# A change to a kernel

A Trainium2 kernel in raw Bass. Each change is traced through the code before it is run; then its result is given, and at the end why.

## The inputs

From the reference program:

~~~python
D_MODEL = 2048
BATCH = 1
SEQ = 256
DEPTH = 1
GRID_W = 64
CTX_LEN = 256
F32 = jnp.float32
HY_WIDTH = D_MODEL
HY_ORDER = 2
HY_SHORT = 3
HY_BANDS = 16
HY_EMB = 2 * HY_BANDS + 1
HY_FFN = 64
HY_MIN_DECAY = math.log(1e-2) / 1.5
HY_MAX_DECAY = math.log(1e-2) / 0.3
SSD_INNER = 2 * D_MODEL
SSD_HEAD_DIM = 64
SSD_HEADS = SSD_INNER // SSD_HEAD_DIM
SSD_STATE = 128
SSD_GROUPS = 8
SSD_HPG = SSD_HEADS // SSD_GROUPS
SSD_CONV = 3
SSD_CHUNK = 128
SSD_CONV_DIM = SSD_INNER + 2 * SSD_GROUPS * SSD_STATE
OFF_X = HY_ORDER * HY_WIDTH + HY_WIDTH
OFF_B = OFF_X + SSD_INNER
OFF_C = OFF_B + SSD_GROUPS * SSD_STATE
OFF_DT = OFF_C + SSD_GROUPS * SSD_STATE
OFF_Z = OFF_DT + 2 * SSD_HEADS
OFF_GATE = OFF_Z + SSD_INNER
N_COLS = OFF_GATE + 2 * D_MODEL
PEER_HEADS = 8
PEER_NKEYS = 128
PEER_EXPERTS = PEER_NKEYS * PEER_NKEYS
PEER_TOPK = 16
PEER_DKEY = 256
PEER_BLOCK = 128
DEEPNORM_ALPHA = (2.0 * DEPTH) ** 0.25
DEEPNORM_BETA = (8.0 * DEPTH) ** -0.25
~~~

The reference program's inputs, by name, type and shape:

~~~text
x: float32 [1, 256, 2048]
c: float32 [1, 2048]
ctx: float32 [1, 256, 2048]
c_ctx: float32 [2048]
ada_w: float32 [1, 2048, 12288]
ada_b: float32 [1, 12288]
w_in: float32 [1, 2048, 20608]
hy_conv_w: float32 [1, 3, 6144]
hy_conv_b: float32 [1, 6144]
hy_ffn_w1: float32 [1, 33, 64]
hy_ffn_b1: float32 [1, 64]
hy_freq1: float32 [1, 64]
hy_ffn_w2: float32 [1, 64, 64]
hy_ffn_b2: float32 [1, 64]
hy_freq2: float32 [1, 64]
hy_ffn_w3: float32 [1, 64, 4096]
hy_skip: float32 [1, 2, 2048]
ssd_conv_w: float32 [1, 3, 6144]
ssd_conv_b: float32 [1, 6144]
ssd_a_log: float32 [1, 2, 64]
ssd_dt_bias: float32 [1, 2, 64]
ssd_d: float32 [1, 2, 64]
ssd_norm_w: float32 [1, 4096]
w_branch_hy: float32 [1, 2048, 2048]
w_branch_ssd: float32 [1, 4096, 2048]
w_out: float32 [1, 2048, 2048]
ln1_g: float32 [1, 2048]
ln1_b: float32 [1, 2048]
peer_wq: float32 [1, 2048, 2048]
peer_subkeys: float32 [1, 8, 2, 128, 128]
peer_u: float32 [1, 16384, 2048]
peer_v: float32 [1, 16384, 2048]
ln2_g: float32 [1, 2048]
ln2_b: float32 [1, 2048]
~~~

## The kernel

This version passes the check below. Parts that the changes do not touch are left out, as marked.

~~~python
from contextlib import ExitStack
import numpy as np
import concourse.bass as bass
from concourse import mybir
ALU = mybir.AluOpType
ACT = mybir.ActivationFunctionType
AX = mybir.AxisListType.X
F32 = mybir.dt.float32
U32 = mybir.dt.uint32
P = 128
D = 2048
T = 256
TT = T // P
KT = D // P
GROUPS = 8
HPG = 8
# ... lines 17 to 19 left out
NMAIN = P
NDFT = 3 * P
HALF = P // 2
CH = 512
NCHUNK = D // CH
ORDER = 2
PH, NKEY, TOPK = 8, 128, 16
ALPHA = 2.0 ** 0.25
RING = 4
# ... lines 29 to 45 left out
SLOTS = 4
# ... lines 47 to 49 left out
class Count:
    def __init__(self, sem):
        self.sem, self.base, self.k, self.per, self.it = sem, 0, 0, 0, None
    def enter(self, it, per, start=0):
        self.base += self.k - start * per
        self.k, self.it, self.per = 0, it, per
# ... lines 56 to 58 left out
        self.k, self.it = 0, None
    def now(self):
        return self.base + self.k if self.it is None else self.it * self.per + (self.base + self.k)
    def inc(self, ins):
        ins.then_inc(self.sem, 1)
        self.k += 1
        return self.now()
def span(lo, n):
    return slice(lo, lo + n) if isinstance(lo, int) else bass.ds(lo, n)
# ... lines 68 to 76 left out
def await_tile(pe, m, start, k, per=0, it=None):
    slot = (start + k) % RING
    full = 16 * ((start + k) // RING + 1)
# ... lines 80 to 91 left out
def block_a(nc, m, d):
    with ExitStack() as ctx:
        def sb(name, shape, dt=F32):
            return ctx.enter_context(nc.sbuf_tensor(name, shape, dt))
        m.spent = []
        def sem(name):
            handle = ctx.enter_context(nc.semaphore(name))
            m.spent.append(handle.num)
            return handle
        ps = m.ps
# ... lines 102 to 116 left out
        h2 = sb("h2", [P, T])
# ... lines 118 to 130 left out
        first = sem("first_small_loaded")
# ... lines 132 to 155 left out
        st = sem("dve_step")
# ... lines 157 to 162 left out
        SLOTS = ORDER * NCHUNK
# ... lines 164 to 168 left out
        with nc.Block() as block:
# ... lines 170 to 263 left out
            def _(v):
                c = Count(st)
                def sine_argument(n, src, bias, freq):
                    arg, k = harg[0:n, :], hk[0:n, :]
# ... lines 268 to 277 left out
                def normalise_x(n):
                    rows = range(TT * n, TT * n + TT)
# ... lines 280 to 302 left out
                def modulation(s):
                    lo = KT * (s % 2) + 4 * (s // 2)
                    v.wait_ge(ada_pe, s + 1)
                    cols = ps[:, MISC, 8 * s:8 * s + 8].rearrange("p (a b) -> p a b", b=2)
# ... lines 307 to 352 left out
            def _(pe):
# ... lines 354 to 366 left out
                def filter_rows(s):
# ... lines 368 to 373 left out
                    for t in range(TT):
                        rows = slice(64 * t, 64 * t + 64)
# ... lines 376 to 444 left out
def block_b(nc, m, d):
    with ExitStack() as ctx:
        def sb(name, shape, dt=F32):
            return ctx.enter_context(nc.sbuf_tensor(name, shape, dt))
        def sem(name):
            return ctx.enter_context(nc.semaphore(name))
        ps = m.ps
# ... lines 452 to 475 left out
        rows = sb("rows", [P, 2, HPG, 3 * P])
# ... lines 477 to 479 left out
        wend, after, ones_t = (chain[:, T * n:T * n + T] for n in range(12, 15))
# ... lines 481 to 533 left out
        st = sem("b_dve_step")
        with nc.Block() as block:
            @block.sync
            def _(sp):
# ... lines 538 to 542 left out
                def load_rows(g):
                    for r in range(2):
                        sp.dma_start(rows[:, r].rearrange("p (o h) n -> p o (h n)", o=1),
                                     d.cum_rows.rearrange("(r g h) n -> r g (h n)", r=2, h=HPG)[r, span(g, 1), :]
                                     .unsqueeze(0).to_broadcast([P, 1, HPG * 3 * P])).then_inc(rows_in, 16)
# ... lines 548 to 568 left out
            def _(pool):
                with pool.Fori(0, GROUPS) as g:
                    pool.wait_ge(decays, g + 1)
                    pool.wait_ge(w_ready, g)
                    for t in range(TT):
                        if t:
                            pool.wait_ge(pstep, 6 * g + 3)
                        for r, mask, dst in ((0, m.mask_f, dd[:, t]), (1, m.mask_b, dtmp[:])):
                            nc.gpsimd.tensor_tensor(dst, mask[:].unsqueeze(1).to_broadcast([P, HPG, P]),
                                                    dtg[:, t, r, :].unsqueeze(2).to_broadcast([P, HPG, P]), ALU.mult).then_inc(pstep, 1)
# ... lines 579 to 581 left out
                    for r in range(2):
                        pool.wait_ge(erow, 4 * g + 2 * r + 2)
                        nc.gpsimd.tensor_tensor(rows[:, r, :, 0:T], rows[:, r, :, 0:T],
                                                cT[:].unsqueeze(1).to_broadcast([P, HPG, T]), ALU.mult).then_inc(ce, 1)
            @block.scalar
            def _(act):
                def middle(g, k, ci, dst, n):
                    act.wait_ge(m.w_used, GROUP_TILES * g + (START_B + k + 1))
                    nc.scalar.activation(dst, ps[:, k % 4, 0:n], ACT.Identity, bias=tap[:, ci, 3:4],
                                         scale=tap[:, ci, 1:2]).then_inc(mid, 1)
# ... lines 592 to 613 left out
                nc.scalar.activation(du, du, ACT.Exp, scale=-1.0).then_inc(dt_act, 1)
# ... lines 615 to 617 left out
                nc.scalar.activation(wend, after, ACT.Exp).then_inc(dt_act, 1)
                act.dma_start(d.cum_rows, cum[:, 0:3 * P]).then_inc(dt_st, 16)
                def group(g, last):
# ... lines 621 to 645 left out
                    for t in range(TT):
                        dia = slice(t * P, (t + 1) * P)
                        nc.scalar.activation(w[:, :, t, dia], w[:, :, t, dia], ACT.Exp).then_inc(off_a, 1)
                    act.wait_ge(off_a, 3 * g + 3)
                    for r in range(2):
                        first, second = slice(r * P, r * P + P), slice((1 - r) * P, (1 - r) * P + P)
                        nc.scalar.activation(rows[:, r, :, first], rows[:, r, :, first], ACT.Exp).then_inc(erow, 1)
                        nc.scalar.activation(rows[:, r, :, second], rows[:, r, :, 2 * P:3 * P], ACT.Exp).then_inc(erow, 1)
# ... lines 654 to 700 left out
            def _(v):
# ... lines 702 to 723 left out
                def split(a):
# ... lines 725 to 777 left out
                def group(g, head, last):
# ... lines 779 to 803 left out
                    nc.vector.tensor_copy(dtg[:], split(m.dtT)[:, :, :, lo]).then_inc(decays, 1)
                    v.wait_ge(decays, g + 1)
                    for t in range(TT):
                        v.wait_ge(t_pe, 5 * g + 2 + t)
                        for r in range(2):
                            nc.vector.tensor_tensor(
                                xw[:, t, r, :].rearrange("p (h n) -> p h n", n=HEAD), ps[:, 4, :].rearrange("p (h n) -> p h n", n=HEAD),
                                wc[:, t, r, :].unsqueeze(2).to_broadcast([P, HPG, HEAD]), ALU.mult).then_inc(xw_v, 1)
                    v.wait_ge(rows_in, 32 * g + 32)
                    v.wait_ge(y_mm, XTILES * g)
                    for t in range(TT):
                        dia = slice(t * P, (t + 1) * P)
# ... lines 816 to 819 left out
                    for t in range(TT):
                        dia = slice(t * P, (t + 1) * P)
# ... lines 822 to 837 left out
                    for t in range(TT):
                        dia = slice(t * P, (t + 1) * P)
# ... lines 840 to 845 left out
                    for t in range(TT):
                        dia = slice(t * P, (t + 1) * P)
# ... lines 848 to 859 left out
                    nc.vector.tensor_reduce(sqs[:], sq[:].rearrange("p a b -> p b a"), AX, ALU.add).then_inc(sq_v, 1)
# ... lines 861 to 863 left out
                    def gate_columns():
                        v.wait_ge(ada_pe, g + 1)
                        nc.vector.tensor_tensor(m.modc[:, span(ADA_PER_GROUP * g + ADA_FIRST, ADA_PER_GROUP), 0], ps[:, 5, 0:ADA_PER_GROUP],
                                                m.adab[:, span(ADA_PER_GROUP * g + ADA_FIRST, ADA_PER_GROUP)], ALU.add).then_inc(ada_v, 1)
# ... lines 868 to 887 left out
            def _(pe):
# ... lines 889 to 905 left out
                def turn_decays():
# ... lines 907 to 912 left out
                    nc.tensor.transpose(ps[:, 7, 2 * P:3 * P], turn_rest, m.ident[:]).then_inc(dt_tr, 1)
# ... lines 914 to 986 left out
def block_c(nc, m, d):
    with ExitStack() as ctx:
        def sb(name, shape, dt=F32):
            return ctx.enter_context(nc.sbuf_tensor(name, shape, dt))
        def sem(name):
            return ctx.enter_context(nc.semaphore(name))
        ps = m.ps
        CT = CH // P
# ... lines 995 to 1025 left out
        with nc.Block() as block:
# ... lines 1027 to 1062 left out
            def _(pool):
                with pool.Fori(0, NCHUNK) as c:
                    for o in range(ORDER):
                        pool.wait_ge(mul, 6 * c + 3 * o + 1)
                        pool.wait_ge(inv_pe, 4 * c + 2 * o)
                        nc.gpsimd.tensor_tensor(yf[:, 0, :], pa[:, 0, :], pa[:, 1, :], ALU.subtract).then_inc(yf_p, 1)
# ... lines 1069 to 1095 left out
            def _(v):
                with v.Fori(0, NCHUNK) as c:
                    def fold(late, early):
                        nc.vector.tensor_tensor(eo[:, 0, :], late, early, ALU.add).then_inc(fold_v, 1)
                        nc.vector.tensor_tensor(eo[:, 1, :], late, early, ALU.subtract).then_inc(fold_v, 1)
                    def unfold(dst, o):
# ... lines 1102 to 1104 left out
                        nc.vector.tensor_tensor(dst[:, 1, :], even[:], ps[:, 3, :], ALU.subtract).then_inc(open_v, 1)
# ... lines 1106 to 1134 left out
                    for t in range(TT):
# ... lines 1136 to 1139 left out
                        cols = slice(t * P, (t + 1) * P)
                        for g in range(2):
                            last = nc.vector.tensor_tensor(m.yhy[:, bass.ds(CT * c + 2 * g, 2), cols], half[:, g], u[:, g, 4:6, cols], ALU.mult)
                        last.then_inc(out_v, 1)
            @block.tensor
            def _(pe):
                with pe.Fori(0, NCHUNK) as c:
# ... lines 1147 to 1155 left out
                    def turn(first):
                        for t in range(TT):
                            for i in range(CT):
                                rows = u[:, i // 2, first + i % 2, P:T] if t else ur[:, i // 2, first + i % 2, :]
# ... lines 1160 to 1202 left out
def block_d(nc, m, d):
    with ExitStack() as ctx:
        def sb(name, shape, dt=F32):
            return ctx.enter_context(nc.sbuf_tensor(name, shape, dt))
        def sem(name):
            return ctx.enter_context(nc.semaphore(name))
        ps = m.ps
        yss = sb("yss", [P, GROUPS, XTILES * T])
        rows = sb("mod_rows_sb", [4 * KT, P])
# ... lines 1212 to 1220 left out
        with nc.Block() as block:
# ... lines 1222 to 1225 left out
            def _(act):
# ... lines 1227 to 1230 left out
                nc.scalar.copy(rows[:], ps[0:4 * KT, 7, 0:P]).then_inc(copied, 1)
                act.wait_ge(copied, 1)
                act.dma_start(d.mod_rows, rows[:]).then_inc(stored, 16)
                act.wait_ge(stored, 16)
                act.dma_start(m.h[:], d.x).then_inc(m.e_in, 16)
                for n, src in enumerate((d.mod_rows[0:KT], d.ln[0], d.ln[1])):
                    act.dma_start(m.u_rows[:, n, :].rearrange("p (o n) -> p o n", o=1),
                                  src.rearrange("(o a) n -> o (a n)", o=1).unsqueeze(0).to_broadcast([P, 1, D])).then_inc(m.e_in, 16)
# ... lines 1239 to 1248 left out
            def _(pe):
                nc.tensor.transpose(ps[0:4 * KT, 7, 0:P], m.modc[:, 2 * KT:6 * KT, 0], m.ident[:]).then_inc(turned, 1)
# ... lines 1251 to 1265 left out
def scale_shift(nc, v, c, rows, mean, rstd, g, b):
    for x, mu in zip(rows, mean):
        t = c.inc(nc.vector.scalar_tensor_tensor(x, x, mu, g, ALU.subtract, ALU.mult))
    v.wait_ge(c.sem, t)
    for x, r in zip(rows, rstd):
        t = c.inc(nc.vector.scalar_tensor_tensor(x, x, r, b, ALU.mult, ALU.add))
    v.wait_ge(c.sem, t)
def block_ef(nc, m, d):
    with ExitStack() as ctx:
        def sb(name, shape, dt=F32):
            return ctx.enter_context(nc.sbuf_tensor(name, shape, dt))
        def sem(name):
            return ctx.enter_context(nc.semaphore(name))
        ps = m.ps
        S = SLOTS
        NB = TOPK // S
        UNITS = TT * PH
        HB = 2 * PH
# ... lines 1284 to 1293 stand in the diff
        mv = sb("e_mv", [P, TT, 2])
        var = sb("e_var", [P, TT])
        rstd = sb("e_rstd", [P, TT])
# ... lines 1297 to 1299 left out
        qst = sb("q_stats", [P, UNITS, 6])
        qmv = sb("q_mv", [P, UNITS, 2])
        qvar = sb("q_var", [P, UNITS])
        qr = sb("q_rstd", [P, UNITS])
        qtmp = sb("q_tmp", [P, UNITS])
        keys = sb("keys", [P, HB, NKEY])
        scores = sb("scores", [P, UNITS * 2, NKEY])
        gate = sb("expert_gate", [P, UNITS * TOPK])
        eidx = sb("expert_indices", [P, UNITS * TOPK], U32)
        iota = sb("iota", [P, TOPK])
        cand, cand2, scan, scan2 = spare[:, 10, :], spare[:, 11, :], spare[:, 14, :], spare[:, 15, :]
        scan, scan2 = (a.rearrange("p (a b) -> p a b", b=NKEY) for a in (scan, scan2))
        hot = spare[:, 12:14, :].rearrange("p s (a b) -> p s a b", b=TOPK)
        best = sb("best", [P, 2, TOPK])
        bidx = sb("best_index", [P, 2, TOPK], U32)
        top = sb("top", [P, TOPK])
        pos = sb("top_position", [P, TOPK], U32)
        bidxf = sb("best_index_f", [P, 2, TOPK])
        rank = sb("rank", [P, 2, TOPK], U32)
        rankf = sb("rank_f", [P, 2, TOPK])
        arg = sb("softmax_arg", [P, TOPK])
        ex = sb("softmax_exp", [P, TOPK])
# ... lines 1322 to 1331 stand in the diff
        rows2_in = sem("f_rows_loaded")
        st = sem("e_dve_step")
        mix_r = sem("mix_read")
# ... lines 1335 to 1347 left out
        sc_pe = sem("scores_computed")
        sc_a = sem("scores_copied")
        sel = sem("select_step")
# ... lines 1351 to 1360 stand in the diff
        dia_a = sem("diagonals_ready")
        ffn_pe = sem("ffn_summed")
        fin_v = sem("ffn_gated")
# ... lines 1364 to 1384 left out
        with nc.Block() as block:
            @block.sync
            def _(sp):
                for dst, src in ((sc2, d.mod_rows[2 * KT:3 * KT]), (sh2, d.mod_rows[KT:2 * KT])):
                    sp.dma_start(dst.rearrange("p (o n) -> p o n", o=1),
                                 src.rearrange("(o a) n -> o (a n)", o=1).unsqueeze(0).to_broadcast([P, 1, D])).then_inc(mods_in, 16)
# ... lines 1391 to 1398 left out
                for dst, src in ((gt2, d.mod_rows[3 * KT:4 * KT]), (lng2, d.ln[2]), (lnb2, d.ln[3])):
                    sp.dma_start(dst.rearrange("p (o n) -> p o n", o=1),
                                 src.rearrange("(o a) n -> o (a n)", o=1).unsqueeze(0).to_broadcast([P, 1, D])).then_inc(rows2_in, 16)
# ... lines 1402 to 1408 left out
            def _(pool):
                pool.wait_ge(mods_in, 32)
                nc.gpsimd.tensor_scalar(sc2, sc2, 1.0, None, ALU.add).then_inc(h2_p, 1)
                pool.wait_ge(h2_p, 1)
                pool.wait_ge(h2_pe, 4)
# ... lines 1414 to 1428 stand in the diff
                def root(dst, src):
                    n = next(roots)
                    act.wait_ge(var_v, n)
# ... lines 1432 to 1434 left out
                def of_queries(group):
                    cols = slice(2 * group[0], 2 * group[-1] + 2)
                    root(qr[:, cols], qvar[:, cols])
                def columns_of(t, quarters):
                    for n in quarters:
                        act.wait_ge(h2_pe, 4 * t + n + 1)
                        for k in range(4):
                            i = 4 * n + k
                            nc.scalar.activation(m.mT[:, i, T + t * P:T + (t + 1) * P], ps[:, 6 + n % 2, k * P:(k + 1) * P], ACT.Identity,
                                                 bias=m.modc[:, 3 * KT + i, 0:1], scale=m.modc[:, 4 * KT + i, 0:1]).then_inc(h2_a, 1)
# ... lines 1445 to 1458 left out
                def copy_scores(n):
                    c, t = PAIRS[n]
                    act.wait_ge(sc_pe, n + 1)
                    nc.scalar.copy(scores[:, HB * t + 4 * c:HB * t + 4 * c + 4, :],
# ... lines 1463 to 1479 stand in the diff
                columns_of(0, range(4))
                of_tile(1)
                of_tile(1)
# ... lines 1483 to 1488 left out
                columns_of(1, range(3, 4))
                copy_queries(0, 1)
                act.wait_ge(arg_v, 1)
# ... lines 1492 to 1498 stand in the diff
                                copy_queries(c, 0)
                                copy_queries(c, 1)
                            if h == 1:
                                of_queries(GROUPS_AT[u])
                        done, new = turns_at(u, h - 1) if h else turns_at(u - 1, NB - 1)
                        if done is not None:
                            copy_scores(done)
                        if new is not None:
                            copy_columns(new)
                with act.Fori(SPLIT, PH) as u:
                    for h in range(NB):
                        batch(u, h)
                for h in range(NB):
                    batch(PH, h)
# ... lines 1513 to 1521 left out
            def _(v):
                c, cs = Count(st), Count(sel)
# ... lines 1524 to 1540 left out
                def mix(t, n):
                    cols = slice(n * CH, (n + 1) * CH)
                    v.wait_ge(m.w_used, START_OUT + 16 * t + 4 * n + 4)
                    nc.vector.tensor_tensor(tmp[:, n % 2, :], gt1[:, cols], ps[:, 4 + n % 2, :], ALU.mult).then_inc(mix_r, 1)
                    v.wait_ge(mix_r, 4 * t + n + 1)
                    nc.vector.scalar_tensor_tensor(m.h[:, t, cols], m.h[:, t, cols], ALPHA, tmp[:, n % 2, :], ALU.mult, ALU.add).then_inc(mix_v, 1)
# ... lines 1547 to 1554 left out
                def normalise_rows(t):
                    nc.vector.tensor_scalar(h2[:, t, :], m.h[:, t, :], mv[:, t, 0:1], rstd[:, t:t + 1],
                                            ALU.subtract, ALU.mult).then_inc(h2_v, 1)
                def normalise_queries(group, meanwhile=None):
                    each = [(2 * n + a, q[:, 2 * ((2 * PAIRS[n][0] + PAIRS[n][1]) % 4) + a, :]) for n in group for a in range(2)]
                    of = slice(2 * group[0], 2 * group[-1] + 2)
# ... lines 1561 to 1569 left out
                        normalise_rows(meanwhile)
                    deviation(qvar[:, of], qr[:, of], qtmp[:, of])
                    for i, a in each:
                        nc.vector.tensor_scalar(a, a, qmv[:, i, 0:1], qr[:, i:i + 1], ALU.subtract, ALU.mult).then_inc(q_v, 1)
# ... lines 1574 to 1628 stand in the diff
                    v.wait_ge(sel, n)
                    n = cs.inc(nc.vector.reciprocal(ssum[:], ssum[:]))
                    v.wait_ge(sel, n)
                    n = cs.inc(nc.vector.tensor_scalar(gate[:, span(TOPK * unit, TOPK)],
                                                       ex[:], ssum[:], None, ALU.mult))
# ... lines 1634 to 1659 stand in the diff
                    nc.vector.tensor_tensor(h2[:, 1, :], h2[:, 1, :], sc2, ALU.mult).then_inc(h2_p, 1)
# ... lines 1661 to 1676 stand in the diff
                        v.wait_ge(ffn_pe, n + 1)
                        nc.vector.tensor_tensor(gated[:, cols], gt2[:, cols], ps[:, 4 + n, :], ALU.mult).then_inc(fin_v, 1)
                        v.wait_ge(fin_v, 4 + n + 1)
                        k = c.inc(nc.vector.scalar_tensor_tensor(m.h[:, 1, cols], m.h[:, 1, cols], ALPHA, gated[:, cols], ALU.mult, ALU.add))
                        v.wait_ge(st, k)
                        k = c.inc(nc.vector.bn_stats(stats[:, 1, n, :], m.h[:, 1, cols]))
                    v.wait_ge(st, k)
                def finish(t, parts):
                    part = [slice(k * D // parts, (k + 1) * D // parts) for k in range(parts)]
                    h = m.h[:, t, :]
                    one = slice(t, t + 1)
# ... lines 1688 to 1690 left out
                    for p in part:
                        c.inc(nc.vector.scalar_tensor_tensor(h[:, p], h[:, p], mv[:, t, 0:1], lng2[:, p], ALU.subtract, ALU.mult))
                    deviation(var[:, one], rstd[:, one], ntmp[:, one])
# ... lines 1694 to 1700 stand in the diff
                    for n in range(4):
                        mix(t, n)
                    normalise_twice(t)
                    if t == 0:
                        normalise_rows(t)
# ... lines 1706 to 1714 stand in the diff
                v.wait_ge(h2_p, 2 * TT + 1)
                for u in range(SPLIT):
                    if u in (1, 3, 5):
                        v.wait_ge(sc_a, {1: 2, 3: 5, 5: 7}[u])
                    for h in range(NB):
                        batch(u, 0, h)
# ... lines 1721 to 1723 left out
                with v.Fori(SPLIT, PH) as u:
                    cs.enter(u, SELECT_STEPS, SPLIT)
                    for h in range(NB):
                        batch(u, 0, h)
                    cs.leave(PH)
                for h in range(NB):
# ... lines 1730 to 1747 left out
            def _(pe):
# ... lines 1749 to 1784 left out
                def turn_queries(n):
# ... lines 1786 to 1789 left out
                    for j in range(4):
                        mm = nc.tensor.transpose(ps[:, TURN_BANK if n else 2, j * P:(j + 1) * P], q[:, 2 * ((2 * c + t) % 4) + j // 2, j % 2 * P:(j % 2 + 1) * P], m.ident[:])
                    mm.then_inc(q_tr, 1)
                def score(n):
                    c, t = PAIRS[n]
                    pe.wait_ge(qT_a, n + 1)
                    if n:
                        pe.wait_ge(sc_a, n)
                    for j in range(4):
# ... lines 1799 to 1823 stand in the diff
                for n in range(4):
                    project_out(0, n)
                project_out(1, 0)
# ... lines 1827 to 1841 left out
                for u in range(SPLIT):
                    for h in range(NB):
                        batch(u, 0, h, first=(u == 0 and h == 0))
                        done, new = turns_at(u, h)
# ... lines 1846 to 1875 left out
        def sb(name, shape, dt=F32):
            return ctx.enter_context(nc.sbuf_tensor(name, shape, dt))
        m.ps = ctx.enter_context(nc.psum_tensor("ps", [P, 8, 512], F32))
# ... lines 1879 to 1881 left out
        m.ident = sb("ident", [P, P])
# ... lines 1883 to 1902 left out
        m.u_rows = sb("u_rows", [P, SLOTS, D])
# ... lines 1904 to 1906 left out
def shape_constants():
# ... lines 1908 to 1912 left out
    halves = np.stack([np.cos(ang), -np.sin(ang)]).reshape(2 * TT, P, NMAIN)
# ... lines 1914 to 1925 left out
    arg = (linspace(1e-4, 15, 16)[None] * w[:, None]).astype(f).astype(np.float64)
# ... lines 1927 to 1930 left out
    return {"dft_filter": filt, "dft_fwd": fwd, "dft_inv": inv, "feats": feats, "window": window,
            "iota": np.tile(np.arange(TOPK), (P, 1)), "sel2": np.arange(P)[:, None] % 32 == np.arange(2)[None]}
# ... lines 1933 to 1937 left out
def layouts(i):
# ... lines 1939 to 1956 left out
    def cols(v):
        return np.ascontiguousarray(v.reshape(-1, P).T)
    out = {
# ... lines 1960 to 1963 left out
        "w_stream": np.concatenate(order),
# ... lines 1965 to 1971 left out
        "taps": np.stack(tap_list).transpose(3, 0, 2, 1),
        "dtp": np.stack([p["ssd_dt_bias"].reshape(-1), p["ssd_a_log"].reshape(-1)], 1),
        "ssd_d": np.repeat(p["ssd_d"].reshape(2, HEADS // 2, 2), HEAD, 2).reshape(2, GROUPS, XTILES, P).transpose(3, 0, 1, 2),
        "norm_w": cols(p["ssd_norm_w"]).reshape(P, GROUPS, XTILES),
        "hy_w1": p["hy_ffn_w1"], "hy_w2": np.concatenate([p["hy_ffn_w2"]] * 2, 1),
        "hy_w3": p["hy_ffn_w3"].reshape(64, ORDER, NCHUNK, CH).transpose(2, 0, 1, 3),
        "hy_ffp": np.tile(np.stack([p["hy_ffn_b1"], p["hy_freq1"], p["hy_ffn_b2"], p["hy_freq2"]], 1), (2, 1)),
# ... lines 1979 to 1985 stand in the diff
    import concourse.bacc as bacc
    from concourse.bass_utils import run_bass_kernel_spmd
    nc = bacc.Bacc("TRN2", target_bir_lowering=False, num_devices=1)
    arrays = layouts({k: np.asarray(v) for k, v in inputs.items()})
    arrays.update({k: v.astype(np.float32) for k, v in shape_constants().items()})
    arrays = {f"in_{k}_dram": np.ascontiguousarray(v) for k, v in arrays.items()}
# ... lines 1992 to 2000 left out
~~~

## The check

Each version is built for the chip and then run in the instruction-level simulator with its race detector on. The run must end, and the outputs must be finite and agree with the reference within bounds. A version can fail by a data race, a semaphore race, a deadlock, NaN or inf, wrong values, a read of memory that it has not written, or a refusal by the build. The simulator fills memory that was never written with NaN and refuses most reads of bytes that still belong to an earlier tile.

## Change 1, to the kernel above

~~~diff
--- before.py
+++ after.py
@@ -1284,10 +1284,11 @@
         QCH = 2
         h2 = m.yhy[:].rearrange("p a b -> p (a b)").rearrange("p (t n) -> p t n", n=D)
         v_rows = m.gates[:].rearrange("p a b -> p (a b)").rearrange("p (s n) -> p s n", n=D)
-        u_slot = [m.u_rows[:, n, :] for n in range(S)]
-        v_slot = [v_rows[:, n, :] for n in range(S)]
-        gt1, lng, lnb = u_slot[0], u_slot[1], u_slot[2]
-        sh2, sc2 = v_slot[0], v_slot[1]
+        half_rows = [m.u_rows[:, n, :] for n in range(S)] + [v_rows[:, n, :] for n in range(S)]
+        u_half, v_half = half_rows[0::2], half_rows[1::2]
+        pair = [rows[:, n:n + 2, :].rearrange("p a b -> p (a b)") for rows in (m.u_rows, v_rows) for n in (0, 2)]
+        gt1, lng, lnb = half_rows[0:3]
+        sh2, sc2 = half_rows[S], half_rows[S + 1]
         gt2, lng2, lnb2, gated = (m.ring[:, n, :] for n in range(4))
         tmp = sb("e_tmp", [P, 2, CH])
         stats = sb("e_stats", [P, TT, 4, 6])
@@ -1322,10 +1323,11 @@
         ssum = sb("softmax_sum", [P, 1])
         idle = sb("idle", [P, 16])
         idx = sb("expert_index", [P, 2, S], U32)
+        idx2 = sb("expert_half_index", [P, 2, S], U32)
         dot = sb("dot", [P, S])
         gel = sb("gelu", [P, S])
         co = sb("coefficient", [P, S])
-        dia = sb("diagonal", [P, 2 * S, P])
+        dia = sb("diagonal", [P, S, P])
         mods_in = sem("e_scale_shift_rows_loaded")
         small = sem("f_small_loaded")
         keys_in = sem("keys_loaded")
@@ -1351,10 +1353,9 @@
         arg_v = sem("softmax_arguments")
         ex_a = sem("softmax_exps")
         idx_v = sem("indices_copied")
-        u_in = [sem(f"u_row_{n}_gathered") for n in range(S)]
-        v_in = [sem(f"v_row_{n}_gathered") for n in range(S)]
-        u_free = sem("u_slots_freed")
-        v_free = sem("v_slots_freed")
+        pair_in = [sem(f"row_pair_{n}_gathered") for n in range(S)]
+        pair_free = sem("pair_slots_freed")
+        dot_v = sem("dot_products_done")
         gel_a = sem("gelu_done")
         co_v = sem("coefficients_ready")
         turns = sem("pool_steps")
@@ -1414,15 +1415,27 @@
                 nc.gpsimd.tensor_tensor(h2[:, 0, :], h2[:, 0, :], sc2, ALU.mult).then_inc(h2_p, 1)
                 pool.wait_ge(h2_p, 2)
                 nc.gpsimd.tensor_tensor(h2[:, 0, :], h2[:, 0, :], sh2, ALU.add).then_inc(h2_p, 1)
-                with pool.Fori(0, UNITS) as u:
+                def gather(n, into, table, rows):
+                    pool.sem_inc(turns, 1)
+                    nc.gpsimd.indirect_dma_start(
+                        into, None, table, bass.IndirectOffsetOnAxis(ap=rows[:, n:n + 1], axis=0)).then_inc(pair_in[n], 16)
+                def batch(u, h):
+                    pool.wait_ge(idx_v, NB * u + (h + 1))
+                    for n in range(S):
+                        pool.wait_ge(pair_free, TOPK * u + (S * h + n + 1))
+                        gather(n, pair[n], d.peer, idx[:, h % 2, :])
+                with pool.Fori(0, UNITS - 1) as u:
                     for h in range(NB):
-                        pool.wait_ge(idx_v, NB * u + (h + 1))
-                        for slots, table, into, free in ((u_slot, d.peer_u, u_in, u_free), (v_slot, d.peer_v, v_in, v_free)):
-                            for n in range(S):
-                                pool.wait_ge(free, TOPK * u + (S * h + n + 1))
-                                pool.sem_inc(turns, 1)
-                                nc.gpsimd.indirect_dma_start(
-                                    slots[n], None, table, bass.IndirectOffsetOnAxis(ap=idx[:, h % 2, n:n + 1], axis=0)).then_inc(into[n], 16)
+                        batch(u, h)
+                for h in range(NB - 1):
+                    batch(UNITS - 1, h)
+                pool.wait_ge(idx_v, NB * UNITS + 1)
+                halves = d.peer.rearrange("e (a n) -> (e a) n", a=2)
+                for n in range(S):
+                    pool.wait_ge(pair_free, TOPK * UNITS - S + n + 1)
+                    gather(n, u_half[n], halves, idx2[:, 0, :])
+                for n in range(S):
+                    gather(n, v_half[n], halves, idx2[:, 1, :])
             @block.scalar
             def _(act):
                 roots = iter(range(1, 20))
@@ -1463,17 +1476,16 @@
                                    ps[:, SCORE_BANK if n else 3, :].rearrange("p (a b) -> p a b", b=NKEY)).then_inc(sc_a, 1)
                 def exps():
                     nc.scalar.activation(ex[:], arg[:], ACT.Exp).then_inc(ex_a, 1)
-                def batch(u, h, first=False, last=False):
+                def batch(u, h, last=False):
                     if h == 2 and not last:
                         act.wait_ge(arg_v, u + 2)
                         exps()
-                    act.wait_ge(u_free, TOPK * u + (S * h + 2 * S))
-                    nc.scalar.activation(gel[:], dot[:], ACT.Gelu_apprx_tanh).then_inc(gel_a, 1)
-                    act.wait_ge(co_v, NB * u + (h + 1))
                     for n in range(S):
-                        if not first:
-                            act.wait_ge(v_free, TOPK * u + (S * h + n + 1 - S))
-                        nc.scalar.activation(dia[:, (h % 2) * S + n, :], m.ident[:], ACT.Copy, scale=co[:, n:n + 1]).then_inc(dia_a, 1)
+                        act.wait_ge(dot_v, TOPK * u + (S * h + n + 1))
+                        nc.scalar.activation(gel[:, n:n + 1], dot[:, n:n + 1], ACT.Gelu_apprx_tanh).then_inc(gel_a, 1)
+                        act.wait_ge(co_v, TOPK * u + (S * h + n + 1))
+                        act.wait_ge(pair_free, TOPK * u + (S * h + n + 1))
+                        nc.scalar.activation(dia[:, n, :], m.ident[:], ACT.Copy, scale=co[:, n:n + 1]).then_inc(dia_a, 1)
                 act.wait_ge(col_v, 1)
                 of_tile(0)
                 of_tile(0)
@@ -1492,7 +1504,7 @@
                 exps()
                 for u in range(SPLIT):
                     for h in range(NB):
-                        batch(u, h, u == 0 and h == 0)
+                        batch(u, h)
                         if u in GROUPS_AT:
                             c = PAIRS[GROUPS_AT[u][-1]][0]
                             if h == 0:
@@ -1574,55 +1586,62 @@
                 def after(n, k):
                     v.wait_ge(sel, n)
                     cs.inc(nc.vector.memset(idle[:, k:k + 1], 0.0))
-                def rank_halves(unit):
-                    n = cs.inc(nc.vector.tensor_copy(scan, scores[:, span(2 * unit, 2), :]))
-                    after(n, 0)
-                    for a in range(2):
-                        n = cs.inc(nc.vector.max(best[:, a, 0:8], scan[:, a, :]))
-                    after(n, 1)
-                    for a in range(2):
-                        cs.inc(nc.vector.max_index(bidx[:, a, 0:8], best[:, a, 0:8], scan[:, a, :]))
-                        n = cs.inc(nc.vector.match_replace(scan2[:, a, :], best[:, a, 0:8], scan[:, a, :], -3.0e38))
-                    after(n, 2)
-                    for a in range(2):
-                        n = cs.inc(nc.vector.max(best[:, a, 8:16], scan2[:, a, :]))
-                    after(n, 3)
-                    for a in range(2):
-                        n = cs.inc(nc.vector.max_index(bidx[:, a, 8:16], best[:, a, 8:16], scan2[:, a, :]))
-                    v.wait_ge(sel, n)
-                def rank_pairs(unit):
-                    cs.inc(nc.vector.tensor_copy(bidxf[:], bidx[:]))
-                    n = cs.inc(nc.vector.tensor_tensor(cand.rearrange("p (a b) -> p a b", b=TOPK),
-                                                       best[:, 0, :].unsqueeze(2).to_broadcast([P, TOPK, TOPK]),
-                                                       best[:, 1, :].unsqueeze(1).to_broadcast([P, TOPK, TOPK]), ALU.add))
-                    after(n, 4)
-                    n = cs.inc(nc.vector.max(top[:, 0:8], cand))
-                    after(n, 5)
-                    cs.inc(nc.vector.max_index(pos[:, 0:8], top[:, 0:8], cand))
-                    n = cs.inc(nc.vector.match_replace(cand2, top[:, 0:8], cand, -3.0e38))
-                    after(n, 6)
-                    n = cs.inc(nc.vector.max(top[:, 8:16], cand2))
-                    after(n, 7)
-                    n = cs.inc(nc.vector.max_index(pos[:, 8:16], top[:, 8:16], cand2))
-                    nc.vector.tensor_scalar(arg[:], top[:], top[:, 0:1], None, ALU.subtract).then_inc(arg_v, 1)
-                    v.wait_ge(sel, n)
-                    cs.inc(nc.vector.tensor_scalar(rank[:, 0, :], pos[:], 4, None, ALU.logical_shift_right))
-                    n = cs.inc(nc.vector.tensor_scalar(rank[:, 1, :], pos[:], TOPK - 1, None, ALU.bitwise_and))
-                    v.wait_ge(sel, n)
-                    n = cs.inc(nc.vector.tensor_copy(rankf[:], rank[:]))
-                    v.wait_ge(sel, n)
-                    for s in range(2):
-                        n = cs.inc(nc.vector.tensor_tensor(hot[:, s], rankf[:, s, :].unsqueeze(2).to_broadcast([P, TOPK, TOPK]),
+                def rank_halves(unit, part):
+                    if part == 0:
+                        n = cs.inc(nc.vector.tensor_copy(scan, scores[:, span(2 * unit, 2), :]))
+                        after(n, 0)
+                        for a in range(2):
+                            cs.inc(nc.vector.max(best[:, a, 0:8], scan[:, a, :]))
+                    elif part == 1:
+                        after(cs.now(), 1)
+                        for a in range(2):
+                            cs.inc(nc.vector.max_index(bidx[:, a, 0:8], best[:, a, 0:8], scan[:, a, :]))
+                            cs.inc(nc.vector.match_replace(scan2[:, a, :], best[:, a, 0:8], scan[:, a, :], -3.0e38))
+                    else:
+                        after(cs.now(), 2)
+                        for a in range(2):
+                            n = cs.inc(nc.vector.max(best[:, a, 8:16], scan2[:, a, :]))
+                        after(n, 3)
+                        for a in range(2):
+                            cs.inc(nc.vector.max_index(bidx[:, a, 8:16], best[:, a, 8:16], scan2[:, a, :]))
+                def rank_pairs(unit, part):
+                    if part == 0:
+                        v.wait_ge(sel, cs.now())
+                        cs.inc(nc.vector.tensor_copy(bidxf[:], bidx[:]))
+                        n = cs.inc(nc.vector.tensor_tensor(cand.rearrange("p (a b) -> p a b", b=TOPK),
+                                                           best[:, 0, :].unsqueeze(2).to_broadcast([P, TOPK, TOPK]),
+                                                           best[:, 1, :].unsqueeze(1).to_broadcast([P, TOPK, TOPK]), ALU.add))
+                        after(n, 4)
+                        cs.inc(nc.vector.max(top[:, 0:8], cand))
+                    elif part == 1:
+                        after(cs.now(), 5)
+                        cs.inc(nc.vector.max_index(pos[:, 0:8], top[:, 0:8], cand))
+                        n = cs.inc(nc.vector.match_replace(cand2, top[:, 0:8], cand, -3.0e38))
+                        after(n, 6)
+                        cs.inc(nc.vector.max(top[:, 8:16], cand2))
+                    elif part == 2:
+                        after(cs.now(), 7)
+                        n = cs.inc(nc.vector.max_index(pos[:, 8:16], top[:, 8:16], cand2))
+                        nc.vector.tensor_scalar(arg[:], top[:], top[:, 0:1], None, ALU.subtract).then_inc(arg_v, 1)
+                        v.wait_ge(sel, n)
+                        cs.inc(nc.vector.tensor_scalar(rank[:, 0, :], pos[:], 4, None, ALU.logical_shift_right))
+                        n = cs.inc(nc.vector.tensor_scalar(rank[:, 1, :], pos[:], TOPK - 1, None, ALU.bitwise_and))
+                        v.wait_ge(sel, n)
+                        n = cs.inc(nc.vector.tensor_copy(rankf[:], rank[:]))
+                        v.wait_ge(sel, n)
+                        for s in range(2):
+                            cs.inc(nc.vector.tensor_tensor(hot[:, s], rankf[:, s, :].unsqueeze(2).to_broadcast([P, TOPK, TOPK]),
                                                            iota[:].unsqueeze(1).to_broadcast([P, TOPK, TOPK]), ALU.is_equal))
-                    v.wait_ge(sel, n)
-                    for s in range(2):
-                        n = cs.inc(nc.vector.tensor_tensor(hot[:, s], hot[:, s], bidxf[:, s, :].unsqueeze(1).to_broadcast([P, TOPK, TOPK]), ALU.mult))
-                    v.wait_ge(sel, n)
-                    n = cs.inc(nc.vector.tensor_reduce(rankf[:], hot[:], AX, ALU.add))
-                    v.wait_ge(sel, n)
-                    n = cs.inc(nc.vector.scalar_tensor_tensor(eidx[:, span(TOPK * unit, TOPK)],
-                                                              rankf[:, 0, :], float(NKEY), rankf[:, 1, :], ALU.mult, ALU.add))
-                    v.wait_ge(sel, n)
+                    else:
+                        v.wait_ge(sel, cs.now())
+                        for s in range(2):
+                            n = cs.inc(nc.vector.tensor_tensor(hot[:, s], hot[:, s], bidxf[:, s, :].unsqueeze(1).to_broadcast([P, TOPK, TOPK]), ALU.mult))
+                        v.wait_ge(sel, n)
+                        n = cs.inc(nc.vector.tensor_reduce(rankf[:], hot[:], AX, ALU.add))
+                        v.wait_ge(sel, n)
+                        n = cs.inc(nc.vector.scalar_tensor_tensor(eidx[:, span(TOPK * unit, TOPK)],
+                                                                  rankf[:, 0, :], float(NKEY), rankf[:, 1, :], ALU.mult, ALU.add))
+                        v.wait_ge(sel, n)
                 def weigh(unit):
                     v.wait_ge(ex_a, unit + 1)
                     n = cs.inc(nc.vector.tensor_reduce(ssum[:], ex[:], AX, ALU.add))
@@ -1634,26 +1653,36 @@
                     v.wait_ge(sel, n)
                 def batch(u, t, h, last=False):
                     step = NB * u + h
-                    v.wait_ge(gel_a, step)
                     for n in range(S):
-                        v.wait_ge(u_in[n], 16 * step + 16)
-                        nc.vector.tensor_tensor_reduce(out=u_slot[n], in0=u_slot[n], in1=h2[:, t, :], scale=1.0, scalar=0.0,
-                                                       op0=ALU.mult, op1=ALU.add, accum_out=dot[:, n:n + 1]).then_inc(u_free, 1)
-                        if n == 1 and not (last and h == NB - 1):
-                            for k in range(S):
-                                v.wait_ge(v_in[k], 16 * step)
+                        v.wait_ge(pair_in[n], 16 * step + 16)
+                        nc.vector.tensor_tensor_reduce(out=u_half[n], in0=u_half[n], in1=h2[:, t, :], scale=1.0, scalar=0.0,
+                                                       op0=ALU.mult, op1=ALU.add, accum_out=dot[:, n:n + 1]).then_inc(dot_v, 1)
+                        if n == 0 and last and h == NB - 2:
+                            for a in range(2):
+                                nc.vector.tensor_scalar(idx2[:, a, :], eidx[:, UNITS * TOPK - S:], 2.0, float(a), ALU.mult, ALU.add).then_inc(idx_v, 1)
+                        elif n == 0 and not (last and h == NB - 1):
                             nc.vector.tensor_copy(idx[:, 1 - h % 2, :], eidx[:, span(TOPK * u + (S * h + S), S)]).then_inc(idx_v, 1)
-                    v.wait_ge(gel_a, step + 1)
-                    v.wait_ge(dia_a, S * step)
-                    nc.vector.tensor_tensor(co[:], gel[:], gate[:, span(TOPK * u + S * h, S)], ALU.mult).then_inc(co_v, 1)
-                    if last:
-                        return
-                    if h == 0:
-                        rank_halves(u + 1)
-                    elif h == 1:
-                        rank_pairs(u + 1)
-                    elif h == 2:
-                        weigh(u + 1)
+                        v.wait_ge(gel_a, S * step + (n + 1))
+                        if not (isinstance(step, int) and step == 0):
+                            v.wait_ge(dia_a, S * step + (n + 1 - S))
+                        nc.vector.tensor_tensor(co[:, n:n + 1], gel[:, n:n + 1], gate[:, span(TOPK * u + (S * h + n), 1)], ALU.mult).then_inc(co_v, 1)
+                        if last:
+                            continue
+                        if h == 0 and n < 3:
+                            rank_halves(u + 1, n)
+                        elif h == 1:
+                            rank_pairs(u + 1, n)
+                        elif h == 2 and n == 2:
+                            weigh(u + 1)
+                def gate_ffn():
+                    v.wait_ge(rows2_in, 48)
+                    v.wait_ge(pair_free, S + TOPK * PH)
+                    for n in range(4):
+                        cols = slice(n * CH, (n + 1) * CH)
+                        nc.vector.tensor_tensor(gated[:, cols], gt2[:, cols], ps[:, n, :], ALU.mult).then_inc(fin_v, 1)
+                    v.wait_ge(fin_v, 4)
+                    n = c.inc(nc.vector.scalar_tensor_tensor(m.h[:, 0, :], m.h[:, 0, :], ALPHA, gated, ALU.mult, ALU.add))
+                    v.wait_ge(st, n)
                 def modulate_rows():
                     v.wait_ge(h2_pe, 8)
                     v.wait_ge(h2_p, 3)
@@ -1661,16 +1690,7 @@
                     v.wait_ge(h2_p, 4)
                     nc.vector.tensor_tensor(h2[:, 1, :], h2[:, 1, :], sh2, ALU.add).then_inc(h2_p, 1)
                     v.wait_ge(h2_p, 5)
-                    nc.vector.memset(co[:], 0.0).then_inc(v_free, S)
-                def gate_ffn():
-                    v.wait_ge(rows2_in, 48)
-                    v.wait_ge(v_free, S + TOPK * PH)
-                    for n in range(4):
-                        cols = slice(n * CH, (n + 1) * CH)
-                        nc.vector.tensor_tensor(gated[:, cols], gt2[:, cols], ps[:, n, :], ALU.mult).then_inc(fin_v, 1)
-                    v.wait_ge(fin_v, 4)
-                    n = c.inc(nc.vector.scalar_tensor_tensor(m.h[:, 0, :], m.h[:, 0, :], ALPHA, gated, ALU.mult, ALU.add))
-                    v.wait_ge(st, n)
+                    nc.vector.memset(idle[:, 8:9], 0.0).then_inc(pair_free, S // 2)
                 def gate_last():
                     for n in range(4):
                         cols = slice(n * CH, (n + 1) * CH)
@@ -1694,7 +1714,7 @@
                     v.wait_ge(st, c.now())
                     for p in part:
                         nc.vector.scalar_tensor_tensor(h[:, p], h[:, p], rstd[:, one], lnb2[:, p], ALU.mult, ALU.add).then_inc(out_v, 1)
-                nc.vector.memset(dot[:], 0.0).then_inc(u_free, S)
+                nc.vector.memset(idle[:, 9:10], 0.0).then_inc(pair_free, S // 2)
                 nc.vector.tensor_scalar(m.modc[:, 4 * KT:5 * KT, 0], m.modc[:, 4 * KT:5 * KT, 0], 1.0, None, ALU.add).then_inc(col_v, 1)
                 v.wait_ge(m.e_in, 64)
                 for t in range(TT):
@@ -1706,9 +1726,10 @@
                 normalise_queries([0], meanwhile=1)
                 v.wait_ge(small, 16)
                 v.wait_ge(sc_a, 1)
-                rank_halves(0)
-                rank_pairs(0)
-                v.wait_ge(u_free, S)
+                for n in range(3):
+                    rank_halves(0, n)
+                for n in range(4):
+                    rank_pairs(0, n)
                 nc.vector.tensor_copy(idx[:, 0, :], eidx[:, 0:S]).then_inc(idx_v, 1)
                 modulate_rows()
                 weigh(0)
@@ -1799,25 +1820,25 @@
                         mm = nc.tensor.matmul(ps[:, SCORE_BANK if n else 3, j * NKEY:(j + 1) * NKEY], qT[:, j // 2, j % 2 * P:(j % 2 + 1) * P], keys[:, 4 * c + j, :], start=True, stop=True)
                     mm.then_inc(sc_pe, 1)
                 def row_product(u, t, h, n, b, first=False, last=False):
-                    return nc.tensor.matmul(ps[:, 4 * t + b, :], dia[:, (h % 2) * S + n, :], v_slot[n][:, b * CH:(b + 1) * CH],
+                    return nc.tensor.matmul(ps[:, 4 * t + b, :], dia[:, n, :], v_half[n][:, b * CH:(b + 1) * CH],
                                             start=first and n == 0, stop=last and n == S - 1)
-                def await_row(u, h, n):
+                def await_row(u, h, n, full=16):
                     step = NB * u + h
                     pe.wait_ge(dia_a, S * step + (n + 1))
-                    pe.wait_ge(v_in[n], 16 * step + 16)
+                    pe.wait_ge(pair_in[n], 16 * step + full)
                 def batch(u, t, h, first=False, last=False):
                     for n in range(S):
                         await_row(u, h, n)
                         for b in range(4):
                             mm = row_product(u, t, h, n, b, first, last)
-                        mm.then_inc(v_free, 1)
+                        mm.then_inc(pair_free, 1)
                 def last_batch(u, t, h):
                     for n in range(2):
-                        await_row(u, h, n)
+                        await_row(u, h, n, 32)
                         for b in range(4):
                             row_product(u, t, h, n, b)
                     for n in range(2, S):
-                        await_row(u, h, n)
+                        await_row(u, h, n, 32)
                     for b in range(4):
                         row_product(u, t, h, 2, b)
                         row_product(u, t, h, 3, b, last=True).then_inc(ffn_pe, 1)
@@ -1979,7 +2000,7 @@
         "hy_skip": p["hy_skip"].reshape(1, -1),
         "ln": np.stack([p["ln1_g"], p["ln1_b"], p["ln2_g"], p["ln2_b"]]).reshape(4, 1, D),
         "keys": keys,
-        "peer_u": p["peer_u"], "peer_v": p["peer_v"],
+        "peer": np.concatenate([p["peer_u"], p["peer_v"]], 1),
     }
     return out
 def kernel(**inputs):
~~~

### Trace

1. Inventory, in diff order.
 - Row views: `half_rows`, `u_half`, `v_half`, `pair` over `m.u_rows` and `v_rows`; `gt1, lng, lnb, sh2, sc2` renamed.
 - `idx2` added; `dia` shrinks from 2S to S slots.
 - `u_in/v_in/u_free/v_free` become `pair_in[n]`, `pair_free`, `dot_v`.
 - Pool: one gather per pair from `d.peer`; the last batch uses two half gathers per slot through `halves`.
 - ScalarE: gelu and diagonal per column.
 - VectorE: `rank_halves`/`rank_pairs` cut into parts, `batch` per column, `idx2` written, `gate_ffn` moved, memsets now on `idle`.
 - VectorE start: `v.wait_ge(u_free, S)` dropped.
 - TensorE: `v_half[n]`, `pair_in[n]`, `full=32` in the last batch.
 - Host: `peer` is the concatenation of u and v.

2. Views, with S=4. `half_rows` is u_rows 0-3, then v_rows 0-3. `u_half` is u_rows0, u_rows2, v_rows0, v_rows2; `v_half` is u_rows1, u_rows3, v_rows1, v_rows3. `pair[0]` covers u_rows 0-1, `pair[2]` covers v_rows 0-1. A 4096-wide row of `peer` therefore puts u in `u_half[n]` and v in `v_half[n]`. `gt1, lng, lnb` are still u_rows 0-2 and `sh2, sc2` still v_rows 0-1, as their loads fill them.

3. Does the first gather overwrite live modulation rows? Pairs 0 and 1 need `pair_free` 1 and 2, given by the opening memset (+2), but also `idx_v` 1, copied after the mixes and normalisations on VectorE. Pairs 2 and 3 need 3 and 4, given by the +2 in `modulate_rows`, which follows `h2_p` 5 and so every sc2/sh2 use. The `idle` columns 8 and 9 are distinct from columns 0-7 used by `after`. The data side closes.

4. Can another increment meet `pair_free` 3? TensorE's first row also adds 1, and no longer follows a gather that waited for the second memset. That row needs `dia_a` 1, hence `co_v` 1, from a VectorE instruction behind the memset, with `weigh(0)` and its `sel` waits between. The Trainium skill (PSUM page) says VectorE's queue is strict FIFO, and the memset's increment fires at its completion. The order rests on that FIFO; a weak point, not a demonstrated fault.

5. Gather reuse at a middle step, u=3, h=1: step 13, slot 2 waits `pair_free` 48+4+3=55. Value 55 is 4 initial + 51 rows, that is rows of steps 0-11 (48) and three rows of step 12. TensorE's row (12,2) is done, and it followed `dia_a`, `co_v`, `gel_a` and `dot_v` for that column, so VectorE's write to `u_half[2]` is done too. This orders both halves.

6. Index reuse. At step 13, n=0, VectorE writes `idx[:, 1 - h % 2, :]`, last read by step 12's gathers. VectorE had waited for all four `pair_in` at step 12. `idx_v` becomes 1+14=15, and step 14's gather waits 15. Consistent.

7. Columns. VectorE writes `dot[n]` at step s after having waited for `gel_a` of step s-1, column n. ACT writes `gel[n]` after the previous `co_v`. `co[n]` waits `dia_a` S*step+n+1-S, its last reader; step 0 skips that. ACT's `dia[n]` waits `pair_free` S*step+n+1, the last TensorE read of the slot. With one buffer set this holds.

8. Does the per-column handshake lock up? VectorE at (s,n) needs the gelu of (s,n); ACT needs `dot_v`, just issued, and earlier TensorE rows. At h=2 ACT first waits `arg_v` u+2, issued in part 2 of h=1. `weigh` at h=2, n=2 needs `ex_a` u+2, issued before ACT's column 0. No cycle appears in the printed lines.

9. Selection counts. New `rank_halves` parts give 4+5+6=15; old 1+1+2+1+4+1+2+1+2=15. New `rank_pairs` gives 4+5+7+4=20; old also 20. `SELECT_STEPS` still fits, and `cs.now()` at each part opening equals the old returned `n`. `rank_pairs` part 0 supplies the wait that formerly ended `rank_halves`.

10. Last unit, steps 60-63. `idx_v` is 63 before step 62's copy point; the two `idx2` writes bring 65, and Pool waits `NB * UNITS + 1`=65. The slice `eidx[:, UNITS * TOPK - S:]` is columns 252-255, matching 16*15+12. Indices 2e and 2e+1 select the halves of row e in `halves`; the largest is 32767, exact in fp32. `idx2` is U32 like `idx`. The values close.

11. Slots of the last batch: u gathers wait `pair_free` 252+n+1, TensorE's row (62,n). The v gathers come later on the same queue, so that wait covers `v_half[n]` as well.

12. Semaphores of the last batch. Both halves use `.then_inc(pair_in[n], 16)`: `gather(n, u_half[n], halves, idx2[:, 0, :])` for four n, then `gather(n, v_half[n], halves, idx2[:, 1, :])` for four n. After step 62, `pair_in[n]` is 63*16=1008. The u half brings 1024, the v half 1040. TensorE waits 16*63+32=1040, which needs both. VectorE waits `16 * step + 16`=1024, meaning the u half only.

13. Is there a wait between the two gathers of slot n? Between them lie only `pool.sem_inc(turns, 1)` and other gathers' issues. All eight can be in flight together. Can the v half's increments help reach 1024? The Trainium skill (DMA page) says a DMA's sixteen increments come from engines finishing independently, and that with two DMAs in flight on one semaphore the wait for the first can pass early on the second's increments. For example, 15 engines of the u gather plus 1 of the v gather make 1024 with a u share missing. Issue order on the Pool queue does not close this.

14. Nothing later on VectorE closes it: its `tensor_tensor_reduce` on `u_half[n]` follows that wait directly. In steps 0-62 each slot has one gather in flight, because the next waits for TensorE's release, so the fault is confined to step 63.

15. Remaining places: `gate_ffn` waits 4+128=132, all rows of the first token tile. SBUF shrinks by 2 KiB less the 32 bytes of `idx2`. The new operands of VectorE and ScalarE are ordinary SBUF operands.

16. Weighing. The pair addressing, counts and reuse close. The open place is VectorE's wait for 1024 on `pair_in[n]`, which increments of two unordered DMAs can meet on any schedule of the last batch; the `pair_free` start is weaker. The forecast is a semaphore race; a detector that treats one queue's DMA increments as ordered would let it pass.

Verdict before the run: it fails with a semaphore race (chance of passing: 35 in 100).

### Result

The version failed with a semaphore race.

~~~text
SemaphoreRace: Pool (I-5394) increments semaphore 236:row_pair_0_gathered from 1024 to 1040 and is not ordered after DVE (I-8725)'s wait for it >= 1024, which can be met by Pool (I-5375) (incremented it to 1024) and also by this update: on hardware the wait may pass after either.
~~~

## Trying a fix

Step 13 found it. `row_pair_0_gathered` is `pair_in[0]`: I-5375 is the u half bringing 1024, I-5394 the v half bringing 1040, and I-8725 VectorE's wait for 1024. The v halves need semaphores of their own, as both halves can then stay in flight.

~~~diff
--- before.py
+++ after.py
@@ -1355,4 +1355,5 @@
         idx_v = sem("indices_copied")
         pair_in = [sem(f"row_pair_{n}_gathered") for n in range(S)]
+        half_in = [sem(f"last_v_row_{n}_gathered") for n in range(S)]
         pair_free = sem("pair_slots_freed")
         dot_v = sem("dot_products_done")
@@ -1416,8 +1417,8 @@
                 pool.wait_ge(h2_p, 2)
                 nc.gpsimd.tensor_tensor(h2[:, 0, :], h2[:, 0, :], sh2, ALU.add).then_inc(h2_p, 1)
-                def gather(n, into, table, rows):
+                def gather(n, into, table, rows, done=pair_in):
                     pool.sem_inc(turns, 1)
                     nc.gpsimd.indirect_dma_start(
-                        into, None, table, bass.IndirectOffsetOnAxis(ap=rows[:, n:n + 1], axis=0)).then_inc(pair_in[n], 16)
+                        into, None, table, bass.IndirectOffsetOnAxis(ap=rows[:, n:n + 1], axis=0)).then_inc(done[n], 16)
                 def batch(u, h):
                     pool.wait_ge(idx_v, NB * u + (h + 1))
@@ -1436,5 +1437,5 @@
                     gather(n, u_half[n], halves, idx2[:, 0, :])
                 for n in range(S):
-                    gather(n, v_half[n], halves, idx2[:, 1, :])
+                    gather(n, v_half[n], halves, idx2[:, 1, :], half_in)
             @block.scalar
             def _(act):
@@ -1823,8 +1824,11 @@
                     return nc.tensor.matmul(ps[:, 4 * t + b, :], dia[:, n, :], v_half[n][:, b * CH:(b + 1) * CH],
                                             start=first and n == 0, stop=last and n == S - 1)
-                def await_row(u, h, n, full=16):
+                def await_row(u, h, n, last=False):
                     step = NB * u + h
                     pe.wait_ge(dia_a, S * step + (n + 1))
-                    pe.wait_ge(pair_in[n], 16 * step + full)
+                    if last:
+                        pe.wait_ge(half_in[n], 16)
+                    else:
+                        pe.wait_ge(pair_in[n], 16 * step + 16)
                 def batch(u, t, h, first=False, last=False):
                     for n in range(S):
@@ -1835,9 +1839,9 @@
                 def last_batch(u, t, h):
                     for n in range(2):
-                        await_row(u, h, n, 32)
+                        await_row(u, h, n, last=True)
                         for b in range(4):
                             row_product(u, t, h, n, b)
                     for n in range(2, S):
-                        await_row(u, h, n, 32)
+                        await_row(u, h, n, last=True)
                     for b in range(4):
                         row_product(u, t, h, 2, b)
~~~

`pair_in[n]` now ends at 1024, reached only by the u half; each `half_in[n]` receives one gather's 16, which TensorE awaits in full. The four added semaphores bring the count back to that of the version before the change, ten against ten, so the limit should hold. The run had reached the last batch, so little of the code remains unexecuted: the final rows, `gate_last` and `finish`; the outputs have not been compared yet. A fault hidden there is the main risk. Chance of passing: 88 in 100.

The patched version passed the check.

The run confirms that one gather per semaphore in the last batch passes the check; it was not run on a chip. The patch cures the fault: the value 1024 on `pair_in[n]` now comes from the u half alone. All eight gathers may still be in flight. TensorE's dropped wait on the u half loses no order, since `dia_a` follows VectorE's use of it through `dot_v`, `gel_a` and `co_v`. No part of the change is given up.

## Why change 1 failed

An increment that a wait did not count is safe when it is ordered after that wait, or after the increments that the wait counted. The v half's increments have neither order: Pool issues the v half without waiting for VectorE's wait or for the u half to land, and nothing orders packets across DMA engines.

Before the change, `u_in[n]` and `v_in[n]` were separate, and each slot's next gather waited for its release.

On a chip, `tensor_tensor_reduce` could read stale parts of `u_half[n]` (not run); the Trainium skill's DMA page reports that effect on trn2.

The trace in hindsight. The forecast was right, by the real cause. Steps 12 and 13 decided it, and step 14 rightly confined the fault to step 63. One sentence of step 13 is false: for slots 0 to 2, Pool's `pair_free` waits for the later slots also lie between the two gathers. Those waits are met by TensorE's rows of step 62, so they wait neither for the u half to land nor for VectorE's wait for 1024, and the conclusion of step 13 stands.

Step 10's counts hold: the copy in step s makes `idx_v` s + 2, so it is 63 before step 62's copy point, and the two `idx2` writes make 65. The sums of step 9 hold as well.

The result settles step 16's doubt whether the checker treats one queue's DMA increments as ordered: here it did not. The patched version keeps step 4's order, which the check accepts.

To carry over. When a change lets two DMAs raise the same semaphore, check every wait for the intermediate value: unless the second's increments are ordered after that wait, or after the increments that the wait counts, they can meet it.
